# A change to a kernel

A Trainium2 kernel in Tile for eight cores. Each change is traced through the code before it is run; then its result is given, and at the end why.

## The inputs

From the reference program:

~~~python
D_MODEL = 2048
BATCH = 1
SEQ = 512
DEPTH = 1
CTX_LEN = 256
GRID_W = 64
D_MIX = D_MODEL
W_CONV = D_MIX // 2
W_LRU = D_MIX - W_CONV
N_CONV_GROUPS = 16
N_LRU_HEADS = 16
LRU_HEAD_DIM = W_LRU // N_LRU_HEADS
CONV_A_WIDTH = 3
CONV_A_LEFT = 1
CONV_B_WIDTH = 4
CONV_B_LEFT = 2
LRU_C = 8.0
N_DIR = 2
D_IN_PROJ = 4 * W_CONV + 2 * W_LRU
EPS = 1e-6
kernel_name = "hybrid_conv_rglru_parallel_heads_dit"
_drawn_inputs = setup_float32
def setup_float32(seed: int = 0) -> dict:
    key = jax.random.key(0)
    ks = jax.random.split(key, 20)
    f = jnp.float32
    nrm = lambda k, s, sc: jax.random.normal(k, s, f) * sc
    a0 = jax.random.uniform(ks[17], (DEPTH, N_DIR, W_LRU), f, 0.9, 0.999)
    s = a0 ** (1.0 / LRU_C)
    lru_lambda = jnp.log(s) - jnp.log1p(-s)
    return {
        "x": nrm(ks[0], (BATCH, SEQ, D_MODEL), 1.0),
        "c": nrm(ks[1], (BATCH, D_MODEL), 1.0),
        "ctx": nrm(ks[2], (BATCH, CTX_LEN, D_MODEL), 1.0),
        "c_ctx": nrm(ks[3], (D_MODEL,), 1.0),
        "norm_g": 1.0 + nrm(ks[4], (DEPTH, D_MODEL), 0.02),
        "w_ada": nrm(ks[5], (DEPTH, D_MODEL, 3 * D_MODEL), 0.5 * D_MODEL ** -0.5),
        "b_ada": nrm(ks[6], (DEPTH, 3 * D_MODEL), 0.02),
        "w_in": nrm(ks[7], (DEPTH, D_MODEL, D_IN_PROJ), D_MODEL ** -0.5),
        "w_conv_a": nrm(ks[8], (DEPTH, CONV_A_WIDTH, W_CONV), CONV_A_WIDTH ** -0.5),
        "w_conv_b": nrm(ks[9], (DEPTH, CONV_B_WIDTH, W_LRU), CONV_B_WIDTH ** -0.5),
        "b_conv_b": nrm(ks[10], (DEPTH, W_LRU), 0.02),
        "lru_wa": nrm(ks[11], (DEPTH, N_DIR, N_LRU_HEADS, LRU_HEAD_DIM, LRU_HEAD_DIM), LRU_HEAD_DIM ** -0.5),
        "lru_ba": nrm(ks[12], (DEPTH, N_DIR, W_LRU), 0.02),
        "lru_wx": nrm(ks[13], (DEPTH, N_DIR, N_LRU_HEADS, LRU_HEAD_DIM, LRU_HEAD_DIM), LRU_HEAD_DIM ** -0.5),
        "lru_bx": nrm(ks[14], (DEPTH, N_DIR, W_LRU), 0.02),
        "lru_lambda": lru_lambda,
        "w_out": nrm(ks[15], (DEPTH, D_MIX, D_MODEL), D_MIX ** -0.5),
        "final_g": 1.0 + nrm(ks[16], (D_MODEL,), 0.02),
    }
def setup_float32(seed=0):
    import zlib
    import numpy as np
    out = dict(_drawn_inputs(seed))
    spreads = {}
    factors = {'norm_g': 5.216,
     'lru_ba': 200.0,
     'lru_bx': 200.0,
     'final_g': 22.976,
     'ctx': 48.584,
     'c_ctx': 64.0,
     'b_conv_b': 64.0,
     'lru_lambda': 24.328,
     'w_conv_b': 7.345,
     'lru_wa': 8.0,
     'lru_wx': 8.0}
    for name, (base, spread) in spreads.items():
        noise = np.random.default_rng([zlib.crc32(name.encode()), seed]).standard_normal(out[name].shape)
        drawn = base * np.exp(spread * noise) if base else spread * noise
        out[name] = __import__('jax').numpy.asarray(drawn.astype(out[name].dtype))
    for name, factor in factors.items():
        out[name] = (out[name] * factor).astype(out[name].dtype)
    return out
def setup_inputs():
    return {k: jnp.asarray(v).astype(jnp.bfloat16) for k, v in setup_float32(0).items()}
~~~

## The kernel

This version passes the check below. Lines that stand in the diff are not repeated here, as marked.

~~~python
import concourse.bass as bass
from concourse import mybir
from concourse.libnrt import CoreAddress, get_dma_mask_from_physical, logical_to_physical_core_id
from concourse.masks import make_identity
from concourse.replica_groups import get_cc_xor_peer_info
BF = mybir.dt.bfloat16
F32 = mybir.dt.float32
ACT = mybir.ActivationFunctionType
ALU = mybir.AluOpType
ALL = ("core_a", "core_b", "hbm")
COLS = ("hbm", "core_a", "core_b")
GROUPS = [list(range(8))]
EPS = 1e-6
POOL = [mybir.EngineType.Pool]
def input_shard_spec():
    return {
        "x": (None, None, "hbm"),
        "ctx": (None, None, "hbm"),
        "norm_g": (None, COLS),
        "w_in": (None, "hbm", None),
        "w_conv_a": (None, None, ALL),
        "w_conv_b": (None, None, ALL),
        "b_conv_b": (None, ALL),
        "lru_wa": (None, None, ALL, None, None),
        "lru_wx": (None, None, ALL, None, None),
        "lru_ba": (None, None, ALL),
        "lru_bx": (None, None, ALL),
        "lru_lambda": (None, None, ALL),
        "w_out": (None, None, COLS),
        "final_g": (COLS,),
    }
def physical(arm, rank):
    return logical_to_physical_core_id(arm.logical - arm.logical % 8 + rank, arm.node_id_4)
def kernel(tc, ins, outs):
    nc = tc.nc
    out = outs[0]
    with (
        tc.sbuf_pool(name="sb", bufs=1) as sb,
        tc.psum_pool(name="ps", bufs=1) as ps,
        tc.manual_schedule(),
    ):
        V, A, G, T = nc.vector, nc.scalar, nc.gpsimd, nc.tensor
        dma = nc.sync.dma_start
        def after(inst, other):
            tc.add_manual_dep(
                inst.ins, other.ins.name, mybir.DependencyInfo(mybir.DependencyClass.Sync, mybir.DependencyReason.DATA), reason="pace the loads"
            )
            return inst
        xt = [sb.tile([128, 1024], BF, name=f"xt{i}") for i in range(6)]
        crow = sb.tile([128, 2, 16], BF, name="crow")
        def xload(i):
            src = ins["x"][0, 128 * i : 128 * i + 128, :] if i < 4 else ins["ctx"][0, 128 * i - 512 : 128 * i - 384, :]
            return dma(out=xt[i][:], in_=src)
        wssf = sb.tile([128, 16, 2, 129], F32, name="wss")
        wss = wssf[:].bitcast(BF)
        rfinf = wssf[:].rearrange("p k s c -> p (k s) c")
        rfin = rfinf.bitcast(BF)
        rss = sb.tile([128, 6], F32, name="rss")
        allS = sb.tile([128, 8, 4], F32, name="allS")
        allH = sb.tile([128, 8, 4], F32, name="allH")
        rv_ = {s: sb.tile([128, 512], BF, name=f"rv{s}") for s in range(6)}
        rvc = sb.tile([128, 256], BF, name="rvc")
        rbias = sb.tile([128, 2], F32, name="rbias")
        yall = [sb.tile([128, 8, 512], BF, name="yall0"), sb.tile([128, 8, 512], BF, name="yall1")]
        G.memset(wssf[:, :, 0, 128:129], 0.0)
# ... lines 66 to 71 stand in the diff
        dma(out=prow[2:50, :], in_=ins["b_ada"][0, :].rearrange("(j p) -> j p", p=128))
        prow2 = sb.tile([12, 128], BF, name="prow2")
        adav = ins["w_ada"][0, :, :].rearrange("(p k) c -> p k c", k=16)
# ... lines 75 to 86 stand in the diff
        def winload(s, k0=0, k1=8):
            return dma(out=win[s][:, k0:k1, :], in_=wv[:, k0:k1, bass.ds(jS * 256 + 1024 * s, 256)])
        winload(4, 0, 4)
        dma(out=prow2[0:2, :], in_=ins["lru_ba"][0])
        dma(out=prow2[2:4, :], in_=ins["lru_bx"][0])
# ... lines 92 to 104 stand in the diff
            sems=20,
        ) as cc:
            def pair_send(dst, src, sem):
                for arm in tc.SwitchCoreId(POOL, n=128):
                    peer = get_cc_xor_peer_info(arm.logical, 1, node_id_4=arm.node_id_4)
                    cc.remote_dma(dst, src, remote_sem=cc.sems[sem], pid=peer.peer_pid, routing_id=peer.peer_routing_id, dma_engine_mask=peer.peer_dma_mask)
                cc.wait_inc(cc.sems[sem], 16, acquire=[dst])
            def allgather(dst, src, sem):
                inc = cc.remote_dma_broadcast_einops(dst, src, remote_sem=cc.sems[sem], repeat="R p f -> S p R f")
                cc.wait_inc(cc.sems[sem], inc, acquire=[dst])
            ident = sb.tile([128, 128], BF, name="ident")
            make_identity(nc, ident[:])
            G.dma_start(out=prow[0:2, :], in_=ins["norm_g"][0, :].rearrange("(j p) -> j p", p=128))
            ones = sb.tile([128, 128], BF, name="ones")
            G.memset(ones[:], 1.0)
            eps = sb.tile([128, 1], F32, name="eps")
            G.memset(eps[:], EPS)
            mhalf = sb.tile([128, 6], F32, name="mhalf")
            G.memset(mhalf[:], -0.5)
            wbd = sb.tile([128, 2, 2, 128], BF, name="wbd")
            G.memset(wbd[:], 0.0)
            vl = sb.tile([128, 8, 67], BF, name="vl")
            vc = sb.tile([128, 259], BF, name="vc")
            G.memset(vl[:], 0.0)
            G.memset(vc[:], 0.0)
            tmask = sb.tile([12, 64], BF, name="tmask")
            G.memset(tmask[:], 1.0)
            for base, cm, st_ in ((-9, 1, 1), (72, -1, -1), (-7, 1, 0), (10, -1, 0)):
# ... lines 133 to 146 stand in the diff
                V.tensor_add(rs[:, lo:hi], ss[:, lo:hi], rss[:, lo:hi])
                V.tensor_scalar(rs[:, lo:hi], rs[:, lo:hi], 1.0 / 2048, EPS, op0=ALU.mult, op1=ALU.add)
                G.tensor_tensor(rs[:, lo:hi], rs[:, lo:hi], mhalf[:, lo:hi], op=ALU.pow)
            def bank(name, tag="B"):
                return ps.tile([128, 512], F32, name=name, tag=tag, bufs=4)
            warm = bank("warm")
            def spin(n):
                for _ in range(n):
                    T.matmul(warm[:].rearrange("p (a b) -> p a b", a=4), ident[:], ident[:].unsqueeze(1).broadcast_to([128, 4, 128]), start=True, stop=True)
            th = sb.tile([128, 2, 16], F32, name="th")
            sc2 = sb.tile([128, 16, 2], BF, name="sc2")
            ch = sb.tile([128, 2, 16], F32, name="ch")
            prm = sb.tile([128, 2], F32, name="prm")
            bad = sb.tile([128, 3, 2], F32, name="bad")
            b1 = sb.tile([128, 2], F32, name="b1")
# ... lines 162 to 169 stand in the diff
            def ada(w, pa):
                for j in range(2):
                    for k in range(16):
                        last = T.matmul(pa[:, j, :], w[:, k, 128 * j : 128 * j + 128], sc2[:, k, :], start=(k == 0), stop=(k == 15))
                return last
# ... lines 175 to 212 stand in the diff
            hb = sb.tile([128, 4], F32, name="hb")
            wah = sb.tile([128, 3], F32, name="wah")
            dgb = sb.tile([128, 4, 128], BF, name="dgb")
# ... lines 216 to 222 stand in the diff
            half = lambda t: t[:].rearrange("p (j h) f -> p j h f", h=2)[:, :, bass.ds(halfV, 1), :].rearrange("p j h f -> p j (h f)")
            V.tensor_copy(sown[:], half(allS))
            sq3 = sumsq(3)
            pair_send(rss[:, 0:4], ss[:, 0:4], 0)
            scl = lambda t, k, v: t[:, k // 2, (k % 2) * 2 + v : (k % 2) * 2 + v + 1]
            hT = sb.tile([128, 8, 512], BF, name="hT")
            hT2 = sb.tile([128, 8, 512], BF, name="hT2")
            hTc = sb.tile([128, 8, 256], BF, name="hTc")
            for k in range(8):
                if k < 6:
# ... lines 233 to 242 stand in the diff
            def fold(p, src, n=512):
                T.matmul(p[:, 0:n], ident[:], src, start=False, stop=True)
            def proj(s, off, x=None, last=True, **kw):
                p = bank(f"p{s}")
                pmm(p, s, off, hT2 if x is None else x, 0, 512, last, **kw)
                return p
            sn = {s: sb.tile([128, 512], BF, name=f"sn{s}") for s in range(6)}
            snc = sb.tile([128, 256], BF, name="snc")
            r8 = lambda ap: ap.rearrange("p (a b) -> p a b", a=8)
            after(dma(out=wss[:, 0:8, 0, 0:256], in_=adav[:, 0:8, bass.ds(colS, 256)]), sq3)
            dma(out=wss[:, 8:16, 0, 0:256], in_=adav[:, 8:16, bass.ds(colS, 256)])
            w5 = winload(5)
# ... lines 255 to 263 stand in the diff
                G.tensor_scalar(dgb[:, j, :], ident[:], wb(j), None, op0=ALU.mult)
            ev4 = A.activation(sn[4][:], pvp[:], ACT.Identity)
            pair_send(rss[:, 4:6], ss[:, 4:6], 1)
            pair_send(rv_[4][:], sn[4][:], 2)
            dR = sb.tile([128, 6, 128], BF, name="dR")
            for i in range(4):
                V.tensor_scalar_mul(dR[:, i, :], ident[:], rs[:, i : i + 1])
            tpc = [ps.tile([128, 4, 256], BF, name=f"tpc{m}", tag="A", bufs=4) for m in range(2)]
            for i in range(2):
                for k in range(8):
                    T.transpose(tpc[k // 4][:, k % 4, 128 * i : 128 * i + 128], xt[4 + i][:, 128 * k : 128 * k + 128], ident[:])
            pvo = bank("pvo")
            pmm(pvo, 4, own, hT, 0, 512, last=False, ks=(0, 1, 2, 3))
            pR = bank("pR", "A")
            T.matmul(pR[:], ones[:], dR[:, 0:4, :].rearrange("p a b -> p (a b)"), start=True, stop=True)
            pmm(pvo, 4, own, hT, 0, 512, last=False, ks=(4, 5, 6, 7), first=False)
            Rb = sb.tile([128, 768], BF, name="Rb")
            for k in range(4):
                V.tensor_scalar_mul(hTc[:, k, :], tpc[0][:, k, :], scl(sown, k, 1))
                A.activation(hTc[:, 4 + k, :], tpc[1][:, k, :], ACT.Identity, scale=scl(sown, 4 + k, 1))
                if k == 1:
                    A.activation(Rb[:, 0:512], pR[:], ACT.Identity)
            for k in range(4):
                V.tensor_mul(hT2[:, k, :], hT[:, k, :], Rb[:, 0:512])
                if k == 1:
                    rstd(4, 6)
            pah = ps.tile([128, 2, 2], F32, name="pah", tag="A", bufs=4)
            ada(wss[:, :, 0, :], pah)
# ... lines 292 to 298 stand in the diff
                V.tensor_scalar_mul(dR[:, i, :], ident[:], rs[:, i : i + 1])
            pcx = bank("pcx", "A")
            pmm(pcx, 4, oth, hTc, 0, 256)
            A.activation(snc[:], pcx[:, 0:256], ACT.Identity)
# ... lines 303 to 314 stand in the diff
            def shift(k):
                if k >= 4:
                    A.activation(hT2[:, k, :], hT2[:, k, :], ACT.Identity, bias=scl(shown, k, 0))
                else:
                    V.tensor_scalar(hT2[:, k, :], hT2[:, k, :], scl(shown, k, 0), None, op0=ALU.add)
            pbias = ps.tile([128, 2, 2], F32, name="pbias", tag="A", bufs=4)
            for m in range(2):
# ... lines 322 to 363 stand in the diff
            winload(0)
# ... lines 365 to 371 stand in the diff
            av = [sb.tile([128, 768], F32, name=f"av{d}") for d in range(2)]
            tau = [sb.tile([128, 768], F32, name=f"tau{d}") for d in range(2)]
            st = [sb.tile([128, 768], BF, name=f"st{d}") for d in range(2)]
# ... lines 375 to 400 stand in the diff
            yb = sb.tile([128, 512], BF, name="yb")
# ... lines 402 to 418 stand in the diff
            pgc = ps.tile([128, 2], F32, name="pgc", tag="A", bufs=4)
            for j in range(2):
                for k in range(16):
                    T.matmul(pgc[:, j : j + 1], wgt[:, k, 128 * j : 128 * j + 128], sc2[:, k, 0:1], start=(k == 0), stop=(k == 15))
            V.tensor_add(gcol[:], pgc[:], bad[:, 2, :])
            for j in range(2):
                V.tensor_scalar_mul(dg[:, j, :], ident[:], gcol[:, j : j + 1])
            pgo = proj(3, own)
            pgr = ps.tile([128, 256], F32, name="pgr", tag="A", bufs=4)
            T.matmul(pgr[:], ones[:], dg[:].rearrange("p a b -> p (a b)"), start=True, stop=True)
# ... lines 429 to 493 stand in the diff
                    addr = CoreAddress.from_physical(dst)
                    slot = (me % 2) * 4 + me // 2
                    cc.remote_dma(
                        rfinf[:, 8 * i + slot, :],
                        osbf[:, i, :],
                        remote_sem=cc.sems[15 + i],
                        pid=addr.pnc,
                        routing_id=addr.rid,
                        dma_engine_mask=get_dma_mask_from_physical(physical(arm, me), dst),
                    )
                    if me == 0:
                        total = sum(bin(get_dma_mask_from_physical(physical(arm, r), dst)).count("1") for r in range(8))
                        cc.wait_inc(cc.sems[15 + i], total, acquire=[rfinf[:, 8 * i : 8 * i + 8, :]])
            def finish(i, between=None):
                V.tensor_reduce(
# ... lines 509 to 520 stand in the diff
            ship(0)
            out_a(1)
            ship(1)
            out_b(2)
            out_a(2)
# ... lines 526 to 531 stand in the diff
~~~

## The check

Each version is built for the chip and then run in the instruction-level simulator with its race detector on. The run must end, and the outputs must be finite and agree with the reference within bounds. A version can fail by a data race, a semaphore race, a deadlock, NaN or inf, wrong values, a read of memory that it has not written, or a refusal by the build. The simulator fills memory that was never written with NaN and refuses most reads of bytes that still belong to an earlier tile. Tile gives a tile its slot at its first write; tiles of one tag take their slots in the order in which the code first writes them, while other ready work may be reordered; a deadlock over slots is found when the kernel is built. The race detector takes semaphore waits and drains, with what follows from them, as order. Queue order serves between TensorE's matmuls and transposes, except in the row-tile case below; on another engine it does not order a compute instruction's write after an earlier compute instruction's read, whatever the distance. It also counts as data races, when nothing orders them, two engines on one PSUM bank and 32-partition quadrant, reads included; two matmuls from different row tiles of one tiling mode into one bank and quadrant; and two Pool instructions in which different Q7 cores both read or both write the same 16 partitions, the cores being counted from each operand's start partition. A wait on an engine's compute instruction covers its earlier compute instructions. Most reads of SBUF or PSUM bytes last written under another tensor's name are refused, padding included.

## Change 1, to the kernel above

~~~diff
--- before.py
+++ after.py
@@ -66,6 +66,7 @@
         prow = sb.tile([50, 128], BF, name="prow")
         lam = sb.tile([2, 128], BF, name="lam")
         xload(0)
+        xload(1)
         dma(out=crow[:, 0, :], in_=ins["c"][0, :].rearrange("(p k) -> p k", k=16))
         dma(out=crow[:, 1, :], in_=ins["c_ctx"][:].rearrange("(p k) -> p k", k=16))
         dma(out=lam[:], in_=ins["lru_lambda"][0])
@@ -75,12 +76,12 @@
         wgt = sb.tile([128, 16, 256], BF, name="wsc", tag="wgt")
         pidA = A.partition_id()
         colA = (pidA % 2) * 1024 + (pidA // 2) * 256
-        for h in range(2):
-            A.dma_start(out=wgt[:, 8 * h : 8 * h + 8, :], in_=adav[:, 8 * h : 8 * h + 8, bass.ds(colA + 2048, 256)])
+        for k0, k1 in ((0, 8), (8, 16)):
+            A.dma_start(out=wgt[:, k0:k1, :], in_=adav[:, k0:k1, bass.ds(colA + 2048, 256)])
         pid = nc.sync.partition_id()
         jS = pid // 2
         colS = (pid % 2) * 1024 + jS * 256
-        for i in range(1, 4):
+        for i in range(2, 4):
             xload(i)
         win = [sb.tile([128, 8, 256], BF, name=f"win{s}", tag=f"win{s}") for s in range(6)]
         wv = ins["w_in"][0, :, :].rearrange("(k p) c -> p k c", p=128)
@@ -92,13 +93,14 @@
         dma(out=prow2[4:7, :], in_=ins["w_conv_a"][0])
         dma(out=prow2[7:11, :], in_=ins["w_conv_b"][0])
         dma(out=prow2[11:12, :], in_=ins["b_conv_b"][:, :])
+        pidV = V.partition_id()
+        halfV = pidV % 2
+        colV = halfV * 8 + (pidV // 2) * 2
+        colX = (pidV // 2) * 256
         pidT = T.partition_id()
         own = (pidT % 2) * 128
         oth = 128 - own
         colT = (pidT // 2) * 256
-        pidV = V.partition_id()
-        halfV = pidV % 2
-        colV = halfV * 8 + (pidV // 2) * 2
         with tc.collective(
             replica_groups=GROUPS,
             shared_outs=[t[:] for t in (rss, allS, allH, rvc, rbias, *yall, *rv_.values(), wssf)],
@@ -133,14 +135,13 @@
                 G.affine_select(out=tmask[:], in_=tmask[:], pattern=[[st_, 64]], compare_op=ALU.is_ge, fill=0.0, base=base, channel_multiplier=cm)
             cu = sb.tile([128, 8, 66], BF, name="cu")
             G.memset(cu[:], 0.0)
-            G.memset(wssf[:, :, 1, :], 0.0)
             junk = sb.tile([128, 1], F32, name="junk")
             sqa = sb.tile([128, 1024], BF, name="sqa")
             sqv = sb.tile([128, 1024], BF, name="sqv")
             ss = sb.tile([128, 6], F32, name="ss")
             rs = sb.tile([128, 6], F32, name="rs")
             def sumsq(i):
-                if i != 1 and i != 5:
+                if i not in (0, 1, 5):
                     return A.activation(sqa[:], xt[i][:], ACT.Square, accum_out=ss[:, i : i + 1])
                 return V.scalar_tensor_tensor(sqv[:], xt[i][:], 1.0, xt[i][:], op0=ALU.mult, op1=ALU.mult, accum_out=ss[:, i : i + 1])
             def rstd(lo, hi):
@@ -162,8 +163,9 @@
             sp = sb.tile([128, 2], F32, name="sp")
             m4 = sb.tile([128, 2], F32, name="m4")
             p2 = sb.tile([128, 2], F32, name="p2")
-            plam = ps.tile([128, 2], BF, name="plam", tag="B", bufs=4)
-            ppr = ps.tile([128, 50], BF, name="ppr", tag="B", bufs=4)
+            b1p = sb.tile([128, 2], F32, name="b1p")
+            ppl = ps.tile([128, 52], BF, name="ppl", tag="B", bufs=4)
+            ppr, plam = ppl[:, 0:50], ppl[:, 50:52]
             tpk = [ps.tile([128, 2, 512], BF, name=f"tpk{m}", tag="A", bufs=4) for m in range(4)]
             ms = sb.tile([128, 2, 2], F32, name="ms")
             msh = sb.tile([128, 2, 2], F32, name="msh")
@@ -175,38 +177,38 @@
             def xtrans(i):
                 for k in range(8):
                     T.transpose(tpk[k // 2][:, k % 2, 128 * i : 128 * i + 128], xt[i][:, 128 * k : 128 * k + 128], ident[:])
-            spin(5)
-            T.transpose(plam[:], lam[:], ident[0:2, 0:2])
-            spin(6)
-            T.transpose(ppr[:], prow[:], ident[0:50, 0:50])
+            pa = [ps.tile([128, 2], F32, name=f"pa{j}", tag="B", bufs=4) for j in range(2)]
+            spin(3)
+            T.transpose(plam, lam[:], ident[0:2, 0:2])
+            xtrans(0)
+            spin(1)
+            xtrans(1)
             A.activation(junk[:], eps[:], ACT.Softplus)
-            A.activation(sp[:], plam[:], ACT.Softplus, scale=-1.0)
+            A.activation(sp[:], plam, ACT.Softplus, scale=-1.0)
             A.activation(th[:], crow[:], ACT.Tanh, scale=0.5)
+            sumsq(0)
             V.tensor_scalar(ch[:], crow[:], 0.5, None, op0=ALU.mult)
             V.tensor_scalar_mul(m4[:], sp[:], -4.0)
             V.tensor_scalar_mul(p2[:], sp[:], 2.0)
+            T.transpose(ppr, prow[:], ident[0:50, 0:50])
             for v in range(2):
                 V.scalar_tensor_tensor(sc2[:, :, v], th[:, v, :], 1.0, ch[:, v, :], op0=ALU.add, op1=ALU.mult)
-            sumsq(0)
-            xtrans(0)
             V.tensor_copy(prm[:], ppr[:, 0:2])
             V.tensor_copy(bad[:], ppr[:, 2:50].rearrange("p (s q) -> p s q", s=3)[:, :, bass.ds(colV, 2)])
             V.tensor_scalar_add(b1[:], bad[:, 1, :], 1.0)
-            pa = ps.tile([128, 2, 2], F32, name="pas", tag="B", bufs=4)
-            lastpa = ada(wgt, pa)
-            spin(2)
-            for j in range(2):
-                V.tensor_scalar(ms[:, j, :], pa[:, j, :], b1[:, j : j + 1], prm[:, j : j + 1], op0=ALU.add, op1=ALU.mult)
+            V.tensor_mul(b1p[:], b1[:], prm[:])
+            for k in range(16):
+                for j in range(2):
+                    lastpa = T.matmul(pa[j][:], wgt[:, k, 128 * j : 128 * j + 128], sc2[:, k, :], start=(k == 0), stop=(k == 15))
+            A.activation(ms[:, 1, :], pa[1][:], ACT.Identity, scale=prm[:, 1:2], bias=b1p[:, 1:2])
+            V.tensor_scalar(ms[:, 0, :], pa[0][:], b1[:, 0:1], prm[:, 0:1], op0=ALU.add, op1=ALU.mult)
             allgather(allS[:], ms[:].rearrange("p a b -> p (a b)"), 10)
             after(winload(4, 4, 8), lastpa)
             xload(4)
             xload(5)
-            for i in range(1, 4):
+            sumsq(1)
+            for i in range(2, 4):
                 xtrans(i)
-            ppr2 = ps.tile([128, 12], BF, name="ppr2", tag="B", bufs=4)
-            T.transpose(ppr2[:], prow2[:], ident[0:12, 0:12])
-            pwt = ps.tile([128, 64], F32, name="pwt", tag="B", bufs=4)
-            T.matmul(pwt[:], prow2[:], tmask[:], start=True, stop=True)
             prq = sb.tile([128, 12], F32, name="prq")
             wt = sb.tile([128, 64], F32, name="wt")
             wtl = sb.tile([128, 2, 64], F32, name="wtl")
@@ -216,7 +218,6 @@
             dga = sb.tile([128, 3, 128], BF, name="dga")
             wb = lambda j: prq[:, 7 + j : 8 + j]
             bcv = prq[:, 11:12]
-            sumsq(1)
             sumsq(2)
             sown = sb.tile([128, 4, 4], F32, name="sown")
             shown = sb.tile([128, 4, 4], F32, name="shown")
@@ -233,10 +234,6 @@
                     V.tensor_scalar_mul(hT[:, k, :], tpk[k // 2][:, k % 2, :], scl(sown, k, 0))
                 else:
                     A.activation(hT[:, k, :], tpk[k // 2][:, k % 2, :], ACT.Identity, scale=scl(sown, k, 0))
-            V.tensor_copy(prq[:], ppr2[:])
-            V.tensor_copy(wt[:], pwt[:])
-            V.tensor_scalar_mul(hb[:], prq[:, 0:4], 0.5)
-            V.tensor_scalar_mul(wah[:], prq[:, 4:7], 0.5)
             def pmm(p, s, off, x, lo, n, last=True, ks=(0, 1, 2, 3, 4, 5, 6, 7), first=True):
                 for k in ks:
                     T.matmul(p[:, 0:n], win[s][:, k, bass.ds(off, 128)], x[:, k, lo : lo + n], start=(first and k == ks[0]), stop=(k == ks[-1] and last))
@@ -255,9 +252,16 @@
             for h in range(2):
                 for w, nm in enumerate(("lru_wa", "lru_wx")):
                     dma(out=wbd[64 * h : 64 * h + 64, :, w, 64 * h : 64 * h + 64], in_=ins[nm][0, :, h].rearrange("d i j -> i d j"))
-            spin(2)
             pvp = proj(4, oth, hT, ks=(0, 1, 2, 3, 6, 4, 7, 5))
+            ppr2 = ps.tile([128, 12], BF, name="ppr2", tag="B", bufs=4)
+            T.transpose(ppr2[:], prow2[:], ident[0:12, 0:12])
+            pwt = ps.tile([128, 64], F32, name="pwt", tag="B", bufs=4)
+            T.matmul(pwt[:], prow2[:], tmask[:], start=True, stop=True)
             rstd(0, 4)
+            V.tensor_copy(prq[:], ppr2[:])
+            V.tensor_copy(wt[:], pwt[:])
+            V.tensor_scalar_mul(hb[:], prq[:, 0:4], 0.5)
+            V.tensor_scalar_mul(wah[:], prq[:, 4:7], 0.5)
             sumsq(4)
             after(w5, sumsq(5))
             for j in range(4):
@@ -292,7 +296,6 @@
             for j in range(2):
                 lastmod = V.tensor_scalar(msh[:, j, :], pah[:, j, :], bad[:, 0, j : j + 1], None, op0=ALU.add)
             allgather(allH[:], msh[:].rearrange("p a b -> p (a b)"), 11)
-            after(winload(3), lastmod)
             G.tensor_mul(hT2[:, 7, :], hT[:, 7, :], Rb[:, 0:512])
             fold(pvo, rv_[4][:])
             for i in (4, 5):
@@ -303,12 +306,10 @@
             pair_send(rvc[:], snc[:], 5)
             pcv = bank("pcv", "A")
             pmm(pcv, 4, own, hTc, 0, 256)
-            V.tensor_tensor(vl[:, :, 2:66], r8(pvo[:]), r8(Rb[:, 0:512]), op=ALU.mult)
-            for k in (4, 5, 6):
+            for k in (4, 5):
                 V.tensor_mul(hT2[:, k, :], hT[:, k, :], Rb[:, 0:512])
             pRc = bank("pRc", "A")
             T.matmul(pRc[:, 0:256], ones[:], dR[:, 4:6, :].rearrange("p a b -> p (a b)"), start=True, stop=True)
-            A.activation(Rb[:, 512:768], pRc[:, 0:256], ACT.Identity)
             V.tensor_copy(shown[:], half(allH))
             shb = sb.tile([128, 8, 2], BF, name="shb")
             V.tensor_copy(shb[:].rearrange("p a v -> p (a v)"), shown[:].rearrange("p a b -> p (a b)"))
@@ -322,42 +323,63 @@
                 for k in range(8):
                     T.matmul(pbias[:, m, :], win[4][:, k, 128 * m : 128 * m + 128], shb[:, k, :], start=(k == 0), stop=(k == 7))
             bsb = sb.tile([128, 2, 2], F32, name="bsb")
-            for k in (0, 4, 1, 5, 2, 6, 3, 7):
-                shift(k)
-                if k == 1:
-                    V.tensor_copy(bsb[:, 1, :], pbias[:, bass.ds(1 - halfV, 1), :].rearrange("p a b -> p (a b)"))
-                    bcp = V.tensor_copy(bsb[:, 0, :], pbias[:, bass.ds(halfV, 1), :].rearrange("p a b -> p (a b)"))
+            V.tensor_mul(hT2[:, 6, :], hT[:, 6, :], Rb[:, 0:512])
+            vcf = sb.tile([128, 256], F32, name="vcf")
+            shift(0)
+            shift(4)
+            A.activation(Rb[:, 512:768], pRc[:, 0:256], ACT.Identity)
+            shift(1)
+            V.tensor_copy(bsb[:, 1, :], pbias[:, bass.ds(1 - halfV, 1), :].rearrange("p a b -> p (a b)"))
+            bcp = V.tensor_copy(bsb[:, 0, :], pbias[:, bass.ds(halfV, 1), :].rearrange("p a b -> p (a b)"))
+            shift(5)
+            V.tensor_tensor(vl[:, :, 2:66], r8(pvo[:]), r8(Rb[:, 0:512]), op=ALU.mult)
+            V.tensor_add(vcf[:], pcv[:, 0:256], rvc[:])
+            V.tensor_mul(vc[:, 2:258], vcf[:], Rb[:, 512:768])
+            shift(6)
+            shift(7)
+            shift(2)
+            shift(3)
             pair_send(rbias[:], bsb[:, 1, :], 4)
-            wgt = sb.tile([128, 16, 256], BF, name="wgt", tag="wgt")
-            after(winload(1), bcp)
-            dma(out=wgt[:], in_=adav[:, :, bass.ds(colS + 4096, 256)])
+            after(winload(3), bcp)
+            winload(1)
+            G.memset(wssf[:, :, 1, :], 0.0)
             for j in range(3):
                 G.tensor_scalar(dga[:, j, :], ident[:], wah[:, j : j + 1], None, op0=ALU.mult)
-            vcf = sb.tile([128, 256], F32, name="vcf")
-            V.tensor_add(vcf[:], pcv[:, 0:256], rvc[:])
-            V.tensor_mul(vc[:, 2:258], vcf[:], Rb[:, 512:768])
             pqp = bank("pqp")
-            pmm(pqp, 5, oth, hT2, 0, 512, last=False, ks=(0, 4, 1, 5, 2))
+            pmm(pqp, 5, oth, hT2, 0, 512, last=False, ks=(0, 4, 1, 5))
+            pcl = bank("pcl", "A")
+            for j in range(4):
+                T.matmul(r8(pcl[:]), dgb[:, j, :], vl[:, :, j : j + 64], start=(j == 0), stop=(j == 3))
             pcc = bank("pcc", "A")
             for j in range(4):
                 T.matmul(pcc[:, 0:256], dgb[:, j, :], vc[:, j : j + 256], start=(j == 0), stop=(j == 3))
-            pcl = bank("pcl", "A")
-            for j in range(4):
-                T.matmul(r8(pcl[:]), dgb[:, j, :], vl[:, :, j : j + 64], start=(j == 0), stop=(j == 3))
-            pmm(pqp, 5, oth, hT2, 0, 512, ks=(6, 3, 7), first=False)
+            pmm(pqp, 5, oth, hT2, 0, 512, last=False, ks=(6, 2), first=False)
             btot = sb.tile([128, 2], F32, name="btot")
             xb = sb.tile([128, 1024], BF, name="xb")
             V.tensor_add(btot[:], bsb[:, 0, :], rbias[:])
-            for v in (1, 0):
-                V.tensor_scalar(wtl[:, v, :], wt[:], btot[:, v : v + 1], bcv, op0=ALU.mult, op1=ALU.add)
+            V.tensor_scalar(wtl[:, 0, :], wt[:], btot[:, 0:1], bcv, op0=ALU.mult, op1=ALU.add)
+            V.tensor_tensor(r8(xb[:, 256:768]), r8(pcl[:]), wtl[:, 0, :].unsqueeze(1).broadcast_to([128, 8, 64]), op=ALU.add)
+            V.tensor_scalar(wtl[:, 1, :], wt[:], btot[:, 1:2], bcv, op0=ALU.mult, op1=ALU.add)
             V.tensor_scalar(xb[:, 0:256], pcc[:, 0:256], wtl[:, 1, 32:33], None, op0=ALU.add)
             V.tensor_add(xb[:, 0:2], pcc[:, 0:2], wtl[:, 1, 0:2])
             V.tensor_add(xb[:, 254:256], pcc[:, 254:256], wtl[:, 1, 62:64])
-            A.activation(xb[:, 768:1024], xb[:, 0:256], ACT.Identity)
-            V.tensor_tensor(r8(xb[:, 256:768]), r8(pcl[:]), wtl[:, 0, :].unsqueeze(1).broadcast_to([128, 8, 64]), op=ALU.add)
+            G.tensor_copy(xb[:, 768:1024], xb[:, 0:256])
+            tg = [[sb.tile([128, 768], F32, name=f"tg{d}{w}") for w in range(2)] for d in range(2)]
+            def gates(lat, d):
+                lo_x, n = (256, 512) if lat else (0, 256)
+                for w in range(2):
+                    pg = bank("pg", "A")
+                    T.matmul(pg[:, 0:n], wbd[:, d, w, :], xb[:, lo_x : lo_x + n], start=True, stop=True)
+                    lo = (256 if d == 0 else 0) if lat else (0 if d == 0 else 512)
+                    A.activation(tg[d][w][:, lo : lo + n], pg[:, 0:n], ACT.Tanh, scale=0.5, bias=hb[:, 2 * w + d : 2 * w + d + 1])
+            gates(True, 0)
+            pmm(pqp, 5, oth, hT2, 0, 512, ks=(7, 3), first=False)
+            gates(False, 0)
             ev5 = V.tensor_copy(sn[5][:], pqp[:])
             pair_send(rv_[5][:], sn[5][:], 3)
-            after(winload(2), ev5)
+            wgt = sb.tile([128, 16, 256], BF, name="wgt", tag="wgt")
+            after(dma(out=wgt[:], in_=adav[:, :, bass.ds(colS + 4096, 256)]), ev5)
+            winload(2)
             wout = sb.tile([128, 16, 256], BF, name="wout")
             wov = ins["w_out"][0, :, :].rearrange("(q p) c -> p q c", p=128)
             dma(out=wout[:, 8:16, :], in_=wov[:, 8:16, :])
@@ -365,7 +387,6 @@
             dma(out=wout[:, 0:8, :], in_=wov[:, 0:8, :])
             fgb = sb.tile([128, 256], BF, name="fgb")
             dma(out=fgb[:], in_=ins["final_g"][:].partition_broadcast(128))
-            tg = [[sb.tile([128, 768], F32, name=f"tg{d}{w}") for w in range(2)] for d in range(2)]
             qn = sb.tile([128, 512], F32, name="qn")
             tq = sb.tile([128, 512], F32, name="tq")
             qs = sb.tile([128, 512], BF, name="qs")
@@ -375,26 +396,19 @@
             bv = [sb.tile([128, 768], BF, name=f"bv{d}") for d in range(2)]
             ix = [sb.tile([128, 768], BF, name=f"ix{d}") for d in range(2)]
             hv = [sb.tile([128, 768], BF, name=f"hv{d}") for d in range(2)]
-            def gates(lat, d):
-                lo_x, n = (256, 512) if lat else (0, 256)
-                for w in range(2):
-                    pg = bank("pg", "A")
-                    T.matmul(pg[:, 0:n], wbd[:, d, w, :], xb[:, lo_x : lo_x + n], start=True, stop=True)
-                    lo = (256 if d == 0 else 0) if lat else (0 if d == 0 else 512)
-                    A.activation(tg[d][w][:, lo : lo + n], pg[:, 0:n], ACT.Tanh, scale=0.5, bias=hb[:, 2 * w + d : 2 * w + d + 1])
             def decay(d):
                 A.activation(av[d][:], tg[d][0][:], ACT.Exp, scale=m4[:, d : d + 1], bias=m4[:, d : d + 1])
                 A.activation(tau[d][:], tg[d][0][:], ACT.Tanh, scale=p2[:, d : d + 1], bias=p2[:, d : d + 1])
                 V.scalar_tensor_tensor(ix[d][:], tg[d][1][:], 1.0, xb[:, 256 * d : 256 * d + 768], op0=ALU.add, op1=ALU.mult)
+                V.scalar_tensor_tensor(ix[d][:], av[d][:], 1.0, ix[d][:], op0=ALU.add, op1=ALU.mult)
+            def drive(d):
+                (G if d else V).tensor_mul(bv[d][:], ix[d][:], st[d][:])
             def scan(d):
-                V.tensor_mul(ix[d][:], ix[d][:], st[d][:])
-                V.scalar_tensor_tensor(bv[d][:], av[d][:], 1.0, ix[d][:], op0=ALU.add, op1=ALU.mult)
                 o = slice(None) if d == 0 else slice(None, None, -1)
                 V.tensor_tensor_scan(hv[d][:, o], av[d][:, o], bv[d][:, o], 0.0, op0=ALU.mult, op1=ALU.add)
             gcol = sb.tile([128, 2], F32, name="gcol")
             dg = sb.tile([128, 2, 128], BF, name="dg")
             gtb = sb.tile([128, 256], BF, name="gtb")
-            gf = sb.tile([128, 512], F32, name="gf")
             tgg = sb.tile([128, 512], F32, name="tgg")
             gs = sb.tile([128, 512], F32, name="gs")
             cs = sb.tile([128, 512], BF, name="cs")
@@ -402,17 +416,16 @@
             def gate_fold(lo, hi):
                 for q in range(lo, hi):
                     G.tensor_mul(wout[:, q, :], wout[:, q, :], gtb[:])
-            gates(False, 0)
-            gates(True, 0)
             decay(0)
             pqo = proj(5, own)
+            gates(True, 1)
             gates(False, 1)
-            gates(True, 1)
+            V.tensor_add(qn[:], pqo[:], rv_[5][:])
             decay(1)
             pgp = proj(3, oth)
             V.tensor_copy(sn[3][:], pgp[:])
             pair_send(rv_[3][:], sn[3][:], 6)
-            V.tensor_add(qn[:], pqo[:], rv_[5][:])
+            drive(1)
             for d in range(2):
                 A.activation(st[d][:], tau[d][:], ACT.Sqrt, scale=0.0625)
             A.activation(tq[:], qn[:], ACT.Tanh, scale=0.5)
@@ -429,65 +442,75 @@
             A.activation(gtb[:], pgr[:], ACT.Identity)
             pcp = proj(1, oth)
             A.activation(sn[1][:], pcp[:], ACT.Identity)
-            gate_fold(8, 10)
             pair_send(rv_[1][:], sn[1][:], 7)
-            gate_fold(10, 14)
+            drive(0)
             scan(0)
+            scan(1)
+            gsum = sb.tile([128, 512], F32, name="gsum")
+            V.scalar_tensor_tensor(qs[:], tq[:], 1.0, qn[:], op0=ALU.add, op1=ALU.mult)
+            V.tensor_add(yb[:], hv[0][:, 256:768], hv[1][:, 0:512])
+            V.tensor_mul(yb[:], yb[:], qs[:])
+            V.tensor_add(gsum[:], pgo[:], rv_[3][:])
+            gate_fold(8, 11)
             pco_ = proj(1, own)
-            V.tensor_add(gf[:], pgo[:], rv_[3][:])
-            A.activation(tgg[:], gf[:], ACT.Tanh, scale=0.5)
+            A.activation(tgg[:], gsum[:], ACT.Tanh, scale=0.5)
+            allgather(yall[1][:], yb[:], 12)
             pup = proj(2, oth)
             A.activation(sn[2][:], pup[:], ACT.Identity)
             pair_send(rv_[2][:], sn[2][:], 8)
-            gate_fold(14, 16)
             V.tensor_add(cs[:], pco_[:], rv_[1][:])
-            V.scalar_tensor_tensor(qs[:], tq[:], 1.0, qn[:], op0=ALU.add, op1=ALU.mult)
-            scan(1)
+            gate_fold(11, 14)
             pbp = proj(0, oth)
             A.activation(sn[0][:], pbp[:], ACT.Identity)
             A.activation(junk[:], eps[:], ACT.Sqrt)
             pair_send(rv_[0][:], sn[0][:], 9)
-            gate_fold(0, 3)
-            V.tensor_add(yb[:], hv[0][:, 256:768], hv[1][:, 0:512])
-            V.tensor_mul(yb[:], yb[:], qs[:])
-            allgather(yall[1][:], yb[:], 12)
-            gate_fold(3, 8)
-            V.scalar_tensor_tensor(gs[:], tgg[:], 1.0, gf[:], op0=ALU.add, op1=ALU.mult)
+            gate_fold(14, 16)
+            gate_fold(0, 2)
+            V.scalar_tensor_tensor(gs[:], tgg[:], 1.0, gsum[:], op0=ALU.add, op1=ALU.mult)
             hs = lambda t: slice(256 * t, 256 * t + 256)
             r4 = lambda ap: ap.rearrange("p (a b) -> p a b", a=4)
             ya = [sb.tile([128, 256], BF, name=f"ya{t}") for t in range(2)]
             bg = sb.tile([128, 512], BF, name="bg")
+            su = sb.tile([128, 512], F32, name="su")
+            sbb = sb.tile([128, 512], F32, name="sbb")
             for t in range(2):
                 puo = bank("puo")
-                pmm(puo, 2, own, hT2, 256 * t, 256, last=False)
-                fold(puo, rv_[2][:, hs(t)], 256)
+                pmm(puo, 2, own, hT2, 256 * t, 256)
                 pbo = bank("pbo")
-                pmm(pbo, 0, own, hT2, 256 * t, 256, last=False)
-                fold(pbo, rv_[0][:, hs(t)], 256)
+                pmm(pbo, 0, own, hT2, 256 * t, 256)
                 ct = cu[:, 4 * t : 4 * t + 4, :]
-                V.tensor_tensor(ct[:, :, 1:65], r4(puo[:, 0:256]), r4(cs[:, hs(t)]), op=ALU.mult)
+                V.tensor_add(su[:, hs(t)], puo[:, 0:256], rv_[2][:, hs(t)])
+                V.tensor_tensor(ct[:, :, 1:65], r4(su[:, hs(t)]), r4(cs[:, hs(t)]), op=ALU.mult)
                 pz = bank("pz")
                 for j in range(3):
                     T.matmul(r4(pz[:, 0:256]), dga[:, j, :], ct[:, :, j : j + 64], start=(j == 0), stop=(j == 2))
-                V.tensor_mul(bg[:, hs(t)], pbo[:, 0:256], gs[:, hs(t)])
+                V.tensor_add(sbb[:, hs(t)], pbo[:, 0:256], rv_[0][:, hs(t)])
+                V.tensor_mul(bg[:, hs(t)], sbb[:, hs(t)], gs[:, hs(t)])
                 V.tensor_mul(ya[t][:], pz[:, 0:256], bg[:, hs(t)])
                 allgather(yall[0][:, :, hs(t)], ya[t][:], 13 + t)
+                gate_fold(2 + 3 * t, 5 + 3 * t)
             osbf = sb.tile([128, 4, 129], F32, name="osb")
             osb = osbf[:].bitcast(BF)
             sqo = sb.tile([128, 256], BF, name="sqo")
             po = [ps.tile([128, 256], F32, name=f"po{i}", tag="A", bufs=4) for i in range(4)]
             def out_b(i):
-                T.matmul(po[i][:], ident[:], xt[i][:, bass.ds(colT, 256)], start=True, stop=False)
+                if i == 3:
+                    T.matmul(po[i][:], ident[:], xt[i][:, bass.ds(colT, 256)], start=True, stop=False)
                 for r in range(8):
-                    T.matmul(po[i][:], yall[1][:, r, 128 * i : 128 * i + 128], wout[:, 8 + r, :], start=False, stop=False)
+                    T.matmul(po[i][:], yall[1][:, r, 128 * i : 128 * i + 128], wout[:, 8 + r, :], start=(i < 3 and r == 0), stop=False)
             def out_a(i):
                 for r in range(8):
                     T.matmul(po[i][:], yall[0][:, r, 128 * i : 128 * i + 128], wout[:, r, :], start=False, stop=(r == 7))
+            xo = [sb.tile([128, 256], F32, name=f"xo{i}") for i in range(3)]
             tot = sb.tile([128, 4], F32, name="tot")
             fin = [sb.tile([128, 8, 256], BF, name=f"fin{i}", tag=f"win{(4, 5, 3, 1)[i]}") for i in range(4)]
             def ship(i):
-                A.activation(sqo[:], po[i][:], ACT.Square, accum_out=osbf[:, i, 128:129])
-                V.tensor_mul(osb[:, i, 0:256], po[i][:], fgb[:])
+                res = po[i]
+                if i < 3:
+                    res = xo[i]
+                    V.tensor_add(res[:], po[i][:], xt[i][:, bass.ds(colX, 256)])
+                A.activation(sqo[:], res[:], ACT.Square, accum_out=osbf[:, i, 128:129])
+                V.tensor_mul(osb[:, i, 0:256], res[:], fgb[:])
                 for arm in tc.SwitchCoreId(POOL, n=128):
                     me = arm.logical % 8
                     dst = physical(arm, 0)
@@ -509,12 +532,14 @@
                     tot[:, i : i + 1], rfinf[:, 8 * i : 8 * i + 8, 128:129].rearrange("p a b -> p (a b)"), axis=mybir.AxisListType.X, op=ALU.add
                 )
                 A.activation(tot[:, i : i + 1], tot[:, i : i + 1], ACT.Sqrt, scale=1.0 / 2048, bias=eps[:])
-                if between is not None:
-                    ship(between)
                 V.reciprocal(tot[:, i : i + 1], tot[:, i : i + 1])
-                for e in range(2):
-                    V.tensor_scalar_mul(fin[i][:, 4 * e : 4 * e + 4, :], rfin[:, 8 * i + 4 * e : 8 * i + 4 * e + 4, 0:256], tot[:, i : i + 1])
-                    dma(out=out[0, 128 * i : 128 * i + 128, 1024 * e : 1024 * e + 1024], in_=fin[i][:, 4 * e : 4 * e + 4, :].rearrange("p a b -> p (a b)"))
+                n = 4 if i == 3 else 2
+                w = 8 // n
+                for e in range(n):
+                    V.tensor_scalar_mul(fin[i][:, w * e : w * e + w, :], rfin[:, 8 * i + w * e : 8 * i + w * e + w, 0:256], tot[:, i : i + 1])
+                    dma(out=out[0, 128 * i : 128 * i + 128, 256 * w * e : 256 * w * e + 256 * w], in_=fin[i][:, w * e : w * e + w, :].rearrange("p a b -> p (a b)"))
+                    if e == 0 and between is not None:
+                        ship(between)
             out_b(0)
             out_b(1)
             out_a(0)
@@ -526,6 +551,7 @@
             finish(0, 2)
             out_b(3)
             out_a(3)
-            finish(1, 3)
+            ship(3)
+            finish(1)
             finish(2)
             finish(3)
~~~

### Trace

1. Hunks in order, without judgement.
- Loads: `xload(1)` moves before the `crow` loads; the `wgt` loop is rewritten; `colX` is added on V.
- The `wssf[:, :, 1, :]` memset leaves the setup; `sumsq(0)` goes to V; `plam` and `ppr` become slices of one tag-B tile `ppl`; `b1p` is new.
- `pa` becomes two tag-B tiles with an interleaved k/j loop; `ms[:, 1, :]` moves to A; spins are cut.
- `ppr2`, `pwt`, `prq`, `wt`, `hb`, `wah` move behind `pvp`.
- `winload(3)` is now paced by `bcp`; the shift order changes; `vl`, `vcf`, `vc` move up; the memset reappears after `pair_send(rbias...)`; `pqp` is cut into three pieces; `pcl` goes before `pcc`; the `xb` copy goes to G; `gates` moves up; `wgt` loads after `ev5`.
- `decay` takes the `av + 1` product; `drive` is new; `scan` shrinks; `drive(1)`, `drive(0)` and the scans are placed; `gf` becomes `gsum`.
- The folds of `puo` and `pbo` become V adds into `su` and `sbb`; the residual for i < 3 moves into `xo`; the finish pieces and the place of `ship(3)` change.

2. `ppl` in one bank. `T.transpose(plam, ...)` writes columns 50:52, bytes 100 to 104. A reads them in `A.activation(sp[:], plam, ...)`. T then writes columns 0:50 with `T.transpose(ppr, ...)`, and V reads those. Could T write while A reads that bank? Both are one tensor, and Tile serializes same-bank accesses of two engines within a tensor, so the later transpose waits for `sp`. The Trainium skill's PSUM page says that a 2-byte transpose writes word pairs: 50 and 2 are even and bytes 0 and 100 are word-aligned, so every element lands in place.

3. Tag B, four slots. First writes, in order: `warm`, `ppl`, `pa0`, `pa1`, `p4`, `ppr2`, `pwt`, `pvo`, `pqp`, `p5`, `pgp`, `pgo`, `pcp`, `pco_`, `pup`, `pbp`, then `puo`, `pbo` and `pz` for each t. The last spin shown, `spin(1)`, precedes `p4`. `p5` needs the `prq` copy, which comes earlier. `pco_` needs the `qn` add, and `pbp` needs a slot that the A copy into `sn[1]` or the `gsum` add frees; all stand earlier in the code and wait on nothing after them. No cycle appears.

4. Modulation. k = 0 starts `pa[0]` and `pa[1]` in separate banks, k = 7 adds, k = 15 stops. Separate banks keep either start from clearing the other's bits. `scale=prm[:, 1:2], bias=b1p[:, 1:2]` gives pa·prm + b1·prm, the same as (pa + b1)·prm. `b1p` is written by V before it. The operands are [128,1] F32, legal on A.

5. `ppr2` group. Does `dgb` read `prq` before it is written? `V.tensor_copy(prq[:], ppr2[:])` stands before the loop `G.tensor_scalar(dgb[:, j, :], ...wb(j)...)`. `hb` and `wah` are written there as well, ahead of `gates` and `dga`. Closed.

6. The late memset of `wssf[:, :, 1, :]`. A peer's final slice could land first on the receiving core. The peer reaches `ship(0)` only after `out_a(0)`, which needs every core's `yall[0]`. The receiver's own `ya` needs `pz`, which reads `dga`, written by G after the memset; a wait on that G instruction covers its earlier ones. So the memset is ordered first.

7. Tag A. First writes, in order: `tpk0..3`, `tpc`, `pR`, `pah`, `pcx`, `pcv`, `pRc`, `pbias`, `pcl`, `pcc`, the eight `pg`, `pgc`, `pgr`, `po0..3`. When `pcc` is first written, `vc` is ready, so `pcx`, `pcv`, `pRc` and `pbias` have had their last reads; the first `pg` needs the `xb` latent add for its data, and the third takes the slot that this add frees. All are earlier in the code.

8. `pqp`: ks (0,4,1,5), then (6,2), then (7,3), each k once, start only at 0, stop only at 3. `hT2[6]` is multiplied by V before `shift(6)`, and `hT2[7]` by G. The `xb` copy on G is SBUF to SBUF and follows the V writes of 0:256. Both are legal.

9. Recurrence. The three writers and readers are:
`drive(d)`: `(G if d else V).tensor_mul(bv[d][:], ix[d][:], st[d][:])`.
`decay(d)` writes `av[d]`, `tau[d]` and `ix[d]`, and does not write `st[d]`.
The writer of `st` is `A.activation(st[d][:], tau[d][:], ACT.Sqrt, scale=0.0625)`.
Who writes `st[1]` before its first read? In code order: `decay(0)`, `proj(5, own)`, gates, the `qn` add, `decay(1)`, `pgp`, `pair_send(rv_[3]...)`, then `drive(1)`, and only then `for d in range(2):` with the Sqrt. For d = 1 the call selects G, with operands `ix[1]` (written in `decay(1)`) and `st[1]`.

10. Following that. `st` is created in `st = [sb.tile([128, 768], BF, name=f"st{d}") ...]`, each tile with its own name, so no earlier pass filled it. Lines 375 to 418 of the old file are covered by the diff and the listing, and no other store to `st` stands there. A tile gets its slot at its first write, and at `drive(1)` there has been none. Dependencies are tracked from accesses in the order written, so the Pool multiply cannot wait for the later Sqrt; the Sqrt would instead be held behind the multiply as a write after a read. `st[1]` is therefore read with 768 columns on 128 partitions never written. If the bytes were served, they would be NaN or another tile's leftovers, and `bv[1]` would carry them through `scan(1)` to `yb`.

11. For d = 0, `drive(0)` comes after the `rv_[1]` send, well after the Sqrt loop, so `st[0]` is written by then. The fault is confined to d = 1.

12. Remaining places. The rearranged product is ix·(av + 1)·st, the same as before with three bf16 roundings. `su` and `sbb` each take one PSUM input, and `puo` and `pbo` now stop inside `pmm`. For i < 3, `start=(i < 3 and r == 0)` opens the group, and `xo` adds `xt` at `colX`, which equals `colT`. `finish(0, 2)` calls `ship(2)` after `out_a(2)`, and `ship(3)` precedes `finish(3)`. For i = 3, n = 4 and w = 2 cover slots 0:8 and columns 0:2048. New tiles add about 7 KiB per partition, small.

13. Weighing. Slots, banks, the memset and the accumulation groups hold on the printed lines. The read of `st[1]` in `drive(1)` ahead of its only write is certain on every schedule, because Tile's tracking gives the multiply no wait for the later Sqrt and holds the Sqrt behind the multiply as a write after a read. It should be met before any output forms, as a read of a tile that was never written. NaN downstream, or a refusal by the builder of a read from a tile without a slot, is the less likely form of the same fault. The forecast is failure by a read of unwritten memory.

Verdict before the run: it reads memory that it has not written, or goes out of bounds (chance of passing: 3 in 100).

### Result

The version read memory that it had not written, or went out of bounds.

~~~text
concourse.bass_interp.WorkerFailure: Worker process crashed during simulation: 5 (exit code 1), 7 (exit code 1), 8 (exit code 1)
Worker 5 raised RuntimeError: Attempt to read data for sbuf tensor st1_1368 (id: 104) accessed memory that's uninitialized
(The other workers' errors are in this exception's `raised`, and on stderr.)
~~~

## Trying a fix

Steps 9 and 10 found it: worker 5's `st1_1368` (id 104) is `st[1]`, read by the Pool multiply of `drive(1)` ahead of its only write, the Sqrt. The call belongs directly behind the Sqrt loop; `drive(0)` already stands behind it.

~~~diff
--- before.py
+++ after.py
@@ -426,7 +426,7 @@
             V.tensor_copy(sn[3][:], pgp[:])
             pair_send(rv_[3][:], sn[3][:], 6)
-            drive(1)
             for d in range(2):
                 A.activation(st[d][:], tau[d][:], ACT.Sqrt, scale=0.0625)
+            drive(1)
             A.activation(tq[:], qn[:], ACT.Tanh, scale=0.5)
             pgc = ps.tile([128, 2], F32, name="pgc", tag="A", bufs=4)
~~~

The Pool multiply now follows the write of `st[1]` and gains a wait on it; `scan(1)` still comes later. The Sqrt needs only `tau`, which `decay` wrote earlier, so the wait closes no cycle with the sends. No tile or slot is added. The remaining risk is a fault the crash hid, such as the late `wssf` memset, the moved slots or the extra bf16 rounding. The trace's accounts of these look sound. Chance of passing: 86 in 100.

The patched version passed the check.

The run confirms the reordering; the patched version was not run on a chip. The patch cures the fault, adding only the wait that the data requires, and gives up nothing of the change. By the code, a place beside `drive(0)`, ahead of `scan(1)`, would also do; it was not run. The forecast's "extra bf16 rounding" is false: both versions round three times, as step 12 says.

## Why change 1 failed

The deciding rule is that Tile takes dependencies from the accesses in the order in which the code writes them, so in straight code these make no read wait for a writer placed after it. Before the change the multiply by `st[d]` stood inside `scan(d)`, and both scans came after the Sqrt loop.

By the code a chip would also multiply by whatever those bytes held, giving a wrong `bv[1]`, then a wrong `scan(1)` and `yb`; not run.

The trace in hindsight. Step 9 decided it by asking who writes `st[1]` before its first read, and step 10 showed that no dependency reaches a later writer. Step 1 has a false item, which does not touch the verdict: it says that `vl` moves up with `vcf` and `vc`, but the diff moves the `vl` product down, from ahead of the `hT2` products for k = 4, 5, 6 to behind `shift(5)`. Recounted: the new tiles `su`, `sbb`, `xo` and `b1p` add 2048 + 2048 + 3072 + 8 = 7176 bytes per partition before padding, which agrees with the 7 KiB of step 12.

The result settles the doubt left in steps 10 and 13: the build accepted the program, and the simulator refused the read before any NaN was reported. The patched version keeps everything else in the change and passed, so the check reported no fault in the slot orders of steps 3 and 7 or in the late memset of step 6; neither was tested alone.

To carry over. When an instruction is moved earlier, as by splitting it out of a later helper, find for each of its operands the writing line and check that it stands above the new place, for that loop index too. Here the loop index matters, since `drive(0)` was safe and `drive(1)` was not.
